# A change to a kernel

A Trainium2 kernel in Tile. Each change is traced through the code before it is run; then its result is given, and at the end why.

## The inputs

From the reference program:

~~~python
D_MODEL = 1024
BATCH = 1
SEQ = 512
DEPTH = 2
DEC_BATCH = 1
DEC_SEQ = 256
PAST_LEN = 128
GRID_W = 64
HEAD_DIM = 64
NA_HEADS = 8
NA_WIDTH = NA_HEADS * HEAD_DIM
NA_WIN_H_MAX = 8
NA_WIN_W = 16
GQA_Q_HEADS = 8
GQA_KV_HEADS = 2
GQA_Q_WIDTH = GQA_Q_HEADS * HEAD_DIM
GQA_KV_WIDTH = GQA_KV_HEADS * HEAD_DIM
ROPE_AXIS_DIM = HEAD_DIM // 2
ROPE_THETA = 10000.0
Q_BLOCK = 128
EPS = 1e-6
IN_SPLITS = (NA_WIDTH, NA_WIDTH, NA_WIDTH, NA_WIDTH,
             GQA_Q_WIDTH, GQA_KV_WIDTH, GQA_KV_WIDTH, GQA_Q_WIDTH,
             D_MODEL, D_MODEL)
D_IN = sum(IN_SPLITS)
kernel_name = "hybrid_natten_gqa_axial_encoder"
_drawn_inputs = setup_inputs
def setup_inputs(seed: int = 0) -> dict:
    key = jax.random.key(seed)
    ks = jax.random.split(key, 16)
    f32 = jnp.float32
    d = D_MODEL
    nrm = lambda k, shape: jax.random.normal(k, shape, dtype=f32)
    return {
        "x_prompt": nrm(ks[0], (BATCH, SEQ, d)),
        "x_sample": nrm(ks[1], (DEC_BATCH, DEC_SEQ, d)),
        "c_prompt": nrm(ks[2], (BATCH, d)),
        "c_sample": nrm(ks[3], (DEC_BATCH, d)),
        "norm_g": 1.0 + 0.02 * nrm(ks[4], (DEPTH, d)),
        "w_ada": nrm(ks[5], (DEPTH, d, 3 * d)) * (0.5 * d ** -0.5),
        "b_ada": 0.01 * nrm(ks[6], (DEPTH, 3 * d)),
        "w_in": nrm(ks[7], (DEPTH, d, D_IN)) * d ** -0.5,
        "b_gate": 0.01 * nrm(ks[8], (DEPTH, 2 * d)),
        "rpb": 0.02 * nrm(ks[9], (DEPTH, NA_HEADS, 2 * NA_WIN_H_MAX - 1, 2 * NA_WIN_W - 1)),
        "q_norm_g": 1.0 + 0.02 * nrm(ks[10], (DEPTH, HEAD_DIM)),
        "k_norm_g": 1.0 + 0.02 * nrm(ks[11], (DEPTH, HEAD_DIM)),
        "w_pa": nrm(ks[12], (DEPTH, NA_WIDTH, d)) * NA_WIDTH ** -0.5,
        "w_pb": nrm(ks[13], (DEPTH, GQA_Q_WIDTH, d)) * GQA_Q_WIDTH ** -0.5,
        "w_out": nrm(ks[14], (DEPTH, d, d)) * d ** -0.5,
        "final_g": 1.0 + 0.02 * nrm(ks[15], (d,)),
    }
def setup_inputs(seed=0):
    import zlib
    import numpy as np
    out = dict(_drawn_inputs(seed))
    spreads = {}
    factors = {'norm_g': 8.0,
     'b_ada': 8.0,
     'b_gate': 8.0,
     'rpb': 8.0,
     'q_norm_g': 8.0,
     'k_norm_g': 8.0,
     'final_g': 2.847}
    for name, (base, spread) in spreads.items():
        noise = np.random.default_rng([zlib.crc32(name.encode()), seed]).standard_normal(out[name].shape)
        drawn = base * np.exp(spread * noise) if base else spread * noise
        out[name] = __import__('jax').numpy.asarray(drawn.astype(out[name].dtype))
    for name, factor in factors.items():
        out[name] = (out[name] * factor).astype(out[name].dtype)
    return out
~~~

## The kernel

This version passes the check below. Parts that the changes do not touch are left out, as marked.

~~~python
from contextlib import ExitStack
import concourse.bass as bass
import concourse.tile as tile
from concourse import mybir
from concourse._compat import with_exitstack
F32 = mybir.dt.float32
F32R = mybir.dt.float32r
BF16 = mybir.dt.bfloat16
I32 = mybir.dt.int32
AF = mybir.ActivationFunctionType
ALU = mybir.AluOpType
AX = mybir.AxisListType
D = 1024
KC = 8
NP = 512
NS = 256
NT = NP + NS
DEPTH = 2
EPS = 1e-6
# ... lines 20 to 22 left out
def trunk(ctx: ExitStack, tc: tile.TileContext, xT, wst, wad, vec, gain, trig, mask, eye, rpb, yT):
    nc = tc.nc
    A, V, G, T, S = nc.scalar, nc.vector, nc.gpsimd, nc.tensor, nc.sync
    const = ctx.enter_context(tc.tile_pool(name="const", bufs=1))
    hidp = ctx.enter_context(tc.tile_pool(name="hidp", bufs=1))
    wp = ctx.enter_context(tc.tile_pool(name="wp", bufs=2))
    vp = ctx.enter_context(tc.tile_pool(name="vp", bufs=2))
    genp = ctx.enter_context(tc.tile_pool(name="genp", bufs=1))
    ppool = ctx.enter_context(tc.tile_pool(name="ppool", bufs=4))
    ptp = ctx.enter_context(tc.tile_pool(name="ptp", bufs=2))
    up = ctx.enter_context(tc.tile_pool(name="up", bufs=1))
    bmp = ctx.enter_context(tc.tile_pool(name="bmp", bufs=2))
    smp = ctx.enter_context(tc.tile_pool(name="smp", bufs=6))
    drp = ctx.enter_context(tc.tile_pool(name="drp", bufs=1, space=bass.MemoryType.DRAM))
    ps_acc = ctx.enter_context(tc.tile_pool(name="ps_acc", bufs=3, space=bass.MemoryType.PSUM))
    ps_s = ctx.enter_context(tc.tile_pool(name="ps_s", bufs=2, space=bass.MemoryType.PSUM))
    ps_t = ctx.enter_context(tc.tile_pool(name="ps_t", bufs=2, space=bass.MemoryType.PSUM))
    ps_o = ctx.enter_context(tc.tile_pool(name="ps_o", bufs=1, space=bass.MemoryType.PSUM))
    ident = const.tile([128, 128], F32, name="ident")
    ones = const.tile([128, 128], F32, name="ones")
    masks = const.tile([128, 4, 256], BF16, name="masks")
# ... lines 44 to 47 left out
    ada_t = {}
# ... lines 49 to 59 left out
    v_fg = vecs[:, 112:120]
    def pitch(ap):
        return ap.ap[0]
    def mm(out, lhsT, rhs, start, stop):
        T.matmul(out=out, lhsT=lhsT, rhs=rhs, start=start, stop=stop, skip_group_check=True)
    free = [f"g{i}" for i in range(NGEN)]
    owner = {}
    def galloc(shape, dtype, name):
        tag = free.pop(0)
        t = genp.tile(shape, dtype, tag=tag, name=name)
        owner[id(t)] = (tag, t)
        return t
    def gfree(t):
        tag, _ = owner.pop(id(t))
        free.append(tag)
    step_no = [0]
    later = {}
# ... lines 77 to 82 stand in the diff
    def defer(k, fn):
        later.setdefault(step_no[0] + k, []).append(fn)
    def run_later():
        for fn in later.pop(step_no[0], []):
            fn()
    def slot_one():
        for fn in slots.pop(0):
            fn()
    def step(fn):
# ... lines 92 to 97 stand in the diff
                credit[0] -= 1.0
                slot_one()
        else:
            credit[0] = 0.0
        if side:
            scredit[0] += srate[0]
# ... lines 104 to 108 left out
    def side_one():
        for fn in side.pop(0):
            fn()
    def flush_later():
        while later:
            step_no[0] += 1
            run_later()
    raws = {}
    wts = {}
    n_half = wst.shape[0]
    loaded = [0]
    def w_load(upto):
        while loaded[0] < min(upto, n_half):
            i = loaded[0]
            r = wp.tile([128, 1024], F32, tag="raw", name="raw")
            S.dma_start(out=r, in_=wst[i])
            raws[i] = r
            loaded[0] += 1
# ... lines 127 to 143 left out
                wp.tile([128, 8, 256], F32R, tag="whi", name="whi"),
                wp.tile([128, 8, 256], F32R, tag="wlo", name="wlo"),
            )
        hi, lo = wts[name]
        r = raws.pop(i)
        rv = r.rearrange("p (k n) -> p k n", k=4)
        h = hi[:, 4 * k:4 * k + 4, :]
        A.activation(out=h, in_=rv, func=AF.Copy)
        V.tensor_sub(out=lo[:, 4 * k:4 * k + 4, :], in0=rv, in1=h.bitcast(F32))
        done_split[0] += 1
        w_load(i + 3)
    def need_split(name):
        a, n = chunk_of[name]
        while done_split[0] < a + n:
            split_one()
    def ahead(name, at):
        a, n = chunk_of[name]
        nxt = a + n
        if done_split[0] <= nxt + 1 and done_split[0] >= nxt and nxt < len(splits):
            nm = splits[nxt][0]
            nn = chunk_of[nm][1]
# ... lines 165 to 205 stand in the diff
        a = smp.tile([128, n], F32, tag=f"na{n}", name="na", bufs=1)
        V.tensor_scalar(out=y.bitcast(I32), in0=x.bitcast(I32), scalar1=1, scalar2=None,
                        op0=ALU.logical_shift_right)
        V.tensor_scalar(out=y.bitcast(I32), in0=y.bitcast(I32), scalar1=-1, scalar2=0x5F3759DF,
                        op0=ALU.mult, op1=ALU.add)
        for _ in range(3):
            V.scalar_tensor_tensor(out=a, in0=y, scalar=-0.5, in1=y, op0=ALU.mult, op1=ALU.mult)
# ... lines 213 to 245 stand in the diff
        key = ("shift", "a", "gate")[sec]
        dst = ada_t[l, key]
        cols, n = ada_cols.pop((l, sec))
        if n == 4:
            V.tensor_add(out=ada_sc, in0=cols[:, :, 0:2], in1=cols[:, :, 2:4])
            src = ada_sc
        else:
            src = cols[:, :, 0:2]
# ... lines 254 to 257 left out
        V.tensor_add(out=ada_sc, in0=src, in1=b)
# ... lines 259 to 265 left out
        A.activation(out=rows[0:n, :], in_=acc[0:n, :], func=AF.Copy)
# ... lines 267 to 274 left out
        V.tensor_copy(out=cols[:, 2 * i:2 * i + 2, 0:n], in_=pt[:, :, 0:n])
        if i == 3:
            ada_fin(l, sec)
    def ada_slots(l, sec, split, alloc, free_, ahead_):
        out = [[] for _ in range(16 + ahead_ + 4)]
        raw = {}
        hl = {}
        cell = {}
# ... lines 283 to 315 left out
        for k in range(16):
# ... lines 317 to 320 left out
            if k % 4 == 3:
                out[k + ahead_ + 1].append(lambda k=k: rows_(k // 4))
                out[k + ahead_ + 2].append(lambda k=k: col_(k // 4))
        return out
    def pool_alloc(kind, shape, dtype):
        if kind == "raw":
            return ppool.tile(shape, dtype, tag="p", name="adaraw")
# ... lines 328 to 356 stand in the diff
                        cur[b] = ps_acc.tile([128, 2, 256], F32, tag="acc", name="acct")
                    i = 2 * b + j // 2
                    for k in range(4 * (j % 2), 4 * (j % 2) + 4):
# ... lines 360 to 382 stand in the diff
                    def f(g=g, m=m, k0=k0, kk=kk):
# ... lines 384 to 406 stand in the diff
        base = v4[:, tiles]
        off = base.offset
# ... lines 409 to 411 left out
        src = acc.rearrange("p t (r e d) -> p (t r) e d", e=2, d=64)
        A.activation(out=hi_o, in_=src, func=AF.Copy)
        V.tensor_sub(out=lo_o, in0=src, in1=hi_o.bitcast(F32))
    def evac_q(Q, hp, src, sl, fold=False, scale=0.125):
# ... lines 416 to 434 left out
        A.activation(out=h, in_=src[p0:p0 + 64], func=AF.Copy)
        A.activation(out=Kh[p1:p1 + 64, sl], in_=src[p0:p0 + 64], func=AF.Copy)
        V.tensor_sub(out=Kl[p0:p0 + 64, sl], in0=src[p0:p0 + 64], in1=h.bitcast(F32))
        V.tensor_sub(out=Kl[p1:p1 + 64, sl], in0=src[p0:p0 + 64], in1=h.bitcast(F32))
    def evac_o(dst, hp, op, o, n):
        p0 = 64 * hp
        p1 = 64 - p0
        tmp = smp.tile([128, NP], F32, tag="otmp", name="otmp", bufs=1)
        A.activation(out=tmp[p0:p0 + 64, 0:n], in_=op[p1:p1 + 64, 0:n], func=AF.Copy, scale=0.5)
        V.scalar_tensor_tensor(out=dst[p0:p0 + 64, o:o + n], in0=op[p0:p0 + 64, 0:n], scalar=0.5,
                               in1=tmp[p0:p0 + 64, 0:n], op0=ALU.mult, op1=ALU.add)
    def evac_pt(t):
        h = ptp.tile([128, 2, 256], F32R, tag="pth", name="pth")
        lo = ptp.tile([128, 2, 256], F32R, tag="ptl", name="ptl")
        A.activation(out=h, in_=t, func=AF.Copy)
        V.tensor_sub(out=lo, in0=t, in1=h.bitcast(F32))
# ... lines 451 to 454 left out
        S.dma_start(out=U[:, 0:473], in_=bass.AP(base.tensor, base.offset + 236, [[15, 16], [1, 8], [1, 473]]))
        S.dma_start(out=U[:, 474:474 + 709], in_=bass.AP(base.tensor, base.offset, [[15, 32], [1, 4], [1, 709]]))
        bm = bmp.tile([128, 4, 256], F32, tag="bm", name="bm")
        pp = pitch(U)
        def pv(kc0, nk):
            return bass.AP(U.tensor, U.offset + 472 - 15 * kc0, [pp, [-15, nk], [-1, 8]])
# ... lines 461 to 469 left out
        G.tensor_copy(out=bm[:, 2, 160:256], in_=masks[:, 2, 160:256])
        add(bm[:, 3, 96:256], masks[:, 3, 96:256], sv(0, 40), 4)
        G.tensor_copy(out=bm[:, 3, 0:96], in_=masks[:, 3, 0:96])
        return bm
    def na_slots(l, h, base, Q, Kh, Kl, v4, dst, on_done, first):
        st = {}
        hp = h % 2
        hi4 = h % 4
        def at(k, fn):
            while len(slots_abs) <= base + k:
                slots_abs.append([])
            slots_abs[base + k].append(fn)
# ... lines 482 to 496 left out
        def bias_max(u):
            sp = st.pop(("s", u))
            P = ppool.tile([128, 2, 256], F32, tag="p", name="p")
            ss = smp.tile([128, 8], F32, tag="ss", name="ss")
            bm = st["bm"]
# ... lines 502 to 505 left out
            st["p", u] = (P, ss)
        def exps(u):
            P, ss = st["p", u]
            for j in range(2):
                A.activation(out=P[:, j, :], in_=P[:, j, :], func=AF.Exp, scale=-1.0,
                             bias=ss[:, j:j + 1], accum_out=ss[:, 2 + j:3 + j])
# ... lines 512 to 520 stand in the diff
            t = ps_t.tile([128, 2, 256], F32, tag="t", name="tp")
            if w == 2:
                for b in range(2):
                    for j in range(2):
                        T.transpose(t[:, b, 128 * j:128 * j + 128], p_of(4 + j, b), ident)
            else:
                for q in range(2):
                    blk = 2 * w + q
                    if blk in (0, 3):
                        src = p_of(0, 0 if blk == 0 else 1)
                        o = t[:, q, :]
                        T.transpose(bass.AP(o.tensor, o.offset, [pitch(o), [192, 2], [1, 64]]), src, ident)
                        T.transpose(t[:, q, 64:192], p_of(1 if blk == 0 else 3, 0 if blk == 0 else 1), ident)
                    else:
                        T.transpose(t[:, q, 0:128], p_of(blk, 1), ident)
                        T.transpose(t[:, q, 128:256], p_of(blk + 1, 0), ident)
            st["t", w] = t
        def ev(w):
            st["pt", w] = evac_pt(st.pop(("t", w)))
# ... lines 540 to 564 left out
        for u in range(3):
            at(u, lambda u=u: scores(u))
            at(u + 1, lambda u=u: bias_max(u))
            at(u + 2, lambda u=u: exps(u))
            at(u + 3, lambda u=u: norm(u))
        at(3, on_done)
        at(6, lambda: trans(0))
# ... lines 572 to 583 stand in the diff
        vi = 2 * (h // 4) + hp
        def at(k, fn):
            while len(slots_abs) <= base + k:
                slots_abs.append([])
            slots_abs[base + k].append(fn)
# ... lines 589 to 602 left out
            ss = smp.tile([128, 8], F32, tag="ss", name="gss")
# ... lines 604 to 609 left out
        def exps(i):
            sp, ss = st["s", i]
            P = ppool.tile([128, 512], F32, tag="p", name="gp")
            if i < 4:
                A.activation(out=P, in_=sp, func=AF.Exp, bias=ss[:, 0:1], accum_out=ss[:, 2:3])
            else:
                for j in range(2):
                    A.activation(out=P[:, 256 * j:256 * j + 256], in_=sp[:, 256 * j:256 * j + 256], func=AF.Exp,
                                 bias=ss[:, j:j + 1], accum_out=ss[:, 2 + j:3 + j])
            st["p", i] = P
        def norm(i):
            _, ss = st.pop(("s", i))
            P = st["p", i]
# ... lines 623 to 631 stand in the diff
                for j in range(2):
                    if half < 2:
                        b = 2 * w + q
                        src = st["p", 2 * half + j][:, 128 * b:128 * b + 128]
                    else:
                        src = st["p", 4][:, 256 * j + 128 * q:256 * j + 128 * q + 128]
                    T.transpose(t[:, q, 128 * j:128 * j + 128], src, ident)
            st["t", half, w] = t
        def ev(half, w):
            st["pt", half, w] = evac_pt(st.pop(("t", half, w)))
        def pv(half):
            o = ps_o.tile([128, NP], F32, tag="o", name="go")
            nb = 4 if half < 2 else 2
            n = 0
            for b in range(nb):
                for pt in st["pt", half, b // 2]:
                    mm(o[:, 0:256], vg[:, (b if half < 2 else 4 + b), vi, :], pt[:, b % 2, :], n == 0, n == 2 * nb - 1)
                    n += 1
# ... lines 650 to 677 stand in the diff
        n = len(slots_abs) if upto is None else min(upto, len(slots_abs))
        while pushed[0] < n:
            slots.append(slots_abs[pushed[0]])
            pushed[0] += 1
    pushed = [0]
    order = []
    for l in range(DEPTH):
        order += [("va", l, 0), ("va", l, 1)]
        order += [("pair", l, p) for p in range(4)]
        order += [("qb", l, 0), ("qb", l, 1), ("kvb", l)]
        order += [("za", l, 0), ("za", l, 1)]
        for i in range(4):
            order += [("ga", l, i), ("pa", l, i)]
# ... lines 691 to 697 stand in the diff
    todo = list(order)
    def nxt(name):
        assert todo.pop(0) == name, name
    with tc.manual_schedule():
        A.dma_start(out=vecs, in_=vec)
# ... lines 703 to 711 stand in the diff
        V.tensor_scalar(out=cs, in0=u, scalar1=0.5, scalar2=None, op0=ALU.mult)
        c4 = cst[:, 0:32].rearrange("p (k f) -> p k f", f=4)
        csv = cs.rearrange("p (k g) -> p k g", g=2)
# ... lines 715 to 722 stand in the diff
            start[i + 16] += sl
        k = 0
# ... lines 725 to 757 stand in the diff
            slot_base = 0
            for p in range(4):
                nxt(("pair", l, p))
                Qs = [galloc([128, NT], F32R, "Q") for _ in range(2)]
                Khs = [galloc([128, NT], F32R, "Kh") for _ in range(2)]
                Kls = [galloc([128, NT], F32R, "Kl") for _ in range(2)]
# ... lines 764 to 788 left out
            for w in range(2):
                tb = galloc([128, 6, 2, 64], F32, "tab")
                for s in range(2):
                    V.tensor_mul(out=tb[:, :, s, :], in0=tr[:, :, s, :],
                                 in1=gn[:, 2 * w + s].unsqueeze(1).to_broadcast([128, 6, 64]))
                tabs.append(tb)
            gfree(gn)
            gfree(tr)
            GQ = [None] * 8
# ... lines 798 to 827 stand in the diff
                V.tensor_scalar(out=ss, in0=ss, scalar1=1.0 / 64, scalar2=EPS, op0=ALU.mult, op1=ALU.add)
# ... lines 829 to 840 stand in the diff
                cell = {}
                token_chunk(("qb", l, i), lambda b, acc: rope_evac(4, tabs[0], cell, b, acc))
                def fin():
                    cell["o"] = rope_finish(4, cell)
                def tr_(pr):
                    Qs = [galloc([128, NT], F32R, "GQ") for _ in range(2)]
# ... lines 847 to 950 left out
            merged = {}
            rate[0] = len(slots) / 60.0
            for br, (gk, pk) in enumerate((("ga", "pa"), ("gb", "pb"))):
                if br == 1:
                    while slots:
                        slot_one()
                    rate[0] = 1.0
# ... lines 958 to 964 stand in the diff
                    nxt((gk, l, i))
                    ths = {}
                    def gev(m, g, ps, i=i, ths=ths):
                        c, n = RNG[g]
# ... lines 969 to 971 left out
                        A.activation(out=ths[m][:, c:c + n], in_=ps, func=AF.Tanh, scale=0.5,
                                     bias=bgh[:, bc:bc + 1])
                    feat_chunk((gk, l, i), hid, KC, gev)
                    nxt((pk, l, i))
                    def yev(m, g, ps, i=i, ths=ths):
# ... lines 977 to 981 left out
                        if g == 1:
                            if br == 0:
                                mrg[k] = t
                            else:
                                def fin():
# ... lines 987 to 997 stand in the diff
                                    gfree(t)
                                    merged[k] = (hi, lo)
                                defer(1 + m, fin)
                    feat_chunk((pk, l, i), oaz, 4, yev)
                flush_later()
# ... lines 1003 to 1054 stand in the diff
    f = np.float32
    g = {k: np.asarray(v) for k, v in inputs.items()}
    def to_T(x, rows):
        cols = x.shape[0] // rows
        return x.reshape(rows, cols, D).transpose(1, 0, 2).reshape(rows * cols, D).T
    xT = np.concatenate([to_T(g["x_prompt"][0], 8), to_T(g["x_sample"][0], 4)], axis=1)
    w_in, w_ada = g["w_in"], g["w_ada"]
    offs = np.cumsum([0, 512, 512, 512, 512, 512, 128, 128, 512, 1024, 1024])
    qa, ka, va, za, qb, kb, vb, zb, ga, gb = [slice(offs[i], offs[i + 1]) for i in range(10)]
# ... lines 1064 to 1070 left out
    def cols(w, sl, i, n=256):
        return w[:, sl][:, n * i:n * i + n]
    st = []
    for l in range(DEPTH):
# ... lines 1075 to 1088 left out
            st += halves(cols(w, zb, i))
        for i in range(4):
            st += halves(cols(w, gb, i))
# ... lines 1092 to 1097 stand in the diff
        return v.reshape(-1, 128).T
    c = np.stack([g["c_prompt"][0], g["c_sample"][0]])
    cT = c.reshape(2, 8, 128).transpose(2, 1, 0).reshape(128, 16)
    vec = np.concatenate(
        [cT] + [col(g["norm_g"][l]) for l in range(DEPTH)] + [col(g["b_ada"][l]) for l in range(DEPTH)]
# ... lines 1103 to 1115 left out
    NEG = -1e30
    mask = np.full((128, 4, 256), NEG, dtype=f)
# ... lines 1118 to 1130 left out
    mask = mask.astype(ml_dtypes.bfloat16)
# ... lines 1132 to 1138 left out
def kernel(**inputs):
# ... lines 1140 to 1144 left out
    args = [
        nc.dram_tensor(f"in_{n}", arrays[n].shape, mybir.dt.from_np(arrays[n].dtype), kind="ExternalInput").ap()
        for n in _INS
    ]
    args.append(nc.dram_tensor("out_y", (D, NT), F32, kind="ExternalOutput").ap())
# ... lines 1150 to 1157 left out
~~~

## The check

Each version is built for the chip and then run in the instruction-level simulator with its race detector on. The run must end, and the outputs must be finite and agree with the reference within bounds. A version can fail by a data race, a semaphore race, a deadlock, NaN or inf, wrong values, a read of memory that it has not written, or a refusal by the build. The simulator fills memory that was never written with NaN and refuses most reads of bytes that still belong to an earlier tile. Tile gives a tile its slot at its first write; tiles of one tag take their slots in the order in which the code first writes them, while other ready work may be reordered; a deadlock over slots is found when the kernel is built. The race detector takes semaphore waits and drains, with what follows from them, as order. Queue order serves between TensorE's matmuls and transposes, except in the row-tile case below; on another engine it does not order a compute instruction's write after an earlier compute instruction's read, whatever the distance. It also counts as data races, when nothing orders them, two engines on one PSUM bank and 32-partition quadrant, reads included; two matmuls from different row tiles of one tiling mode into one bank and quadrant; and two Pool instructions in which different Q7 cores both read or both write the same 16 partitions, the cores being counted from each operand's start partition. A wait on an engine's compute instruction covers its earlier compute instructions. Most reads of SBUF or PSUM bytes last written under another tensor's name are refused, padding included.

## Change 1, to the kernel above

~~~diff
--- before.py
+++ after.py
@@ -77,6 +77,7 @@
     slots = []
     credit = [0.0]
     rate = [1.0]
+    chain = []
     side = []
     scredit = [0.0]
     srate = [0.5]
@@ -92,6 +93,9 @@
         fn()
         step_no[0] += 1
         run_later()
+        if chain:
+            for g_ in chain.pop(0):
+                g_()
         if slots:
             credit[0] += rate[0]
             while credit[0] >= 1.0 and slots:
@@ -165,41 +169,64 @@
             if done_split[0] < nxt + nn:
                 split_one()
     hid = {}
-    def make_hid(l, xs):
-        rb = rms_bc(xs)
-        pend = []
+    RNG = ((0, NP), (NP, NS))
+    def hid_k(l, g, k, x, rb, st):
+        o, n = RNG[g]
+        hi = hidp.tile([128, n], F32R, tag=f"hh{g}{k}", name=f"hh{g}{k}")
+        lo = hidp.tile([128, n], F32R, tag=f"hl{g}{k}", name=f"hl{g}{k}")
+        t1 = galloc([128, n], F32, "t1")
+        V.scalar_tensor_tensor(out=t1, in0=x, scalar=ada_t[l, "a"][:, k, g:g + 1],
+                               in1=rb, op0=ALU.mult, op1=ALU.mult)
+        A.activation(out=hi, in_=t1, func=AF.Identity, bias=ada_t[l, "shift"][:, k, g:g + 1])
+        hid[g, k] = (hi, lo)
+        st[k] = t1
+    def hid_lo(l, g, k, st):
+        t1 = st.pop(k)
+        hi, lo = hid[g, k]
+        V.scalar_tensor_tensor(out=lo, in0=t1, scalar=ada_t[l, "shift"][:, k, g:g + 1],
+                               in1=hi.bitcast(F32), op0=ALU.add, op1=ALU.subtract)
+        gfree(t1)
+    def hid_chain(l, g, xs):
+        cell = {}
+        st = {}
+        out = rms_chain(g, cell)
+        for k in range(KC + 1):
+            p = []
+            if k < KC:
+                p.append(lambda k=k: hid_k(l, g, k, xs[g][k], cell["rb"], st))
+            if k:
+                p.append(lambda k=k: hid_lo(l, g, k - 1, st))
+            out.append(p)
+        return out
+    def out_chain(g, xs):
+        cell = {}
+        o, n = RNG[g]
+        out = rms_chain(g, cell)
+        def piece(k):
+            y = galloc([128, n], F32, "y")
+            V.scalar_tensor_tensor(out=y, in0=xs[g][k], scalar=v_fg[:, k:k + 1],
+                                   in1=cell["rb"], op0=ALU.mult, op1=ALU.mult)
+            S.dma_start(out=yT[128 * k:128 * k + 128, o:o + n], in_=y)
+            gfree(y)
         for k in range(KC):
-            x = xs[k]
-            hi = hidp.tile([128, NT], F32R, tag=f"hh{k}", name=f"hh{k}")
-            lo = hidp.tile([128, NT], F32R, tag=f"hl{k}", name=f"hl{k}")
-            t1 = galloc([128, NT], F32, "t1")
-            for g, (o, n) in enumerate(((0, NP), (NP, NS))):
-                V.scalar_tensor_tensor(
-                    out=t1[:, o:o + n], in0=x[:, o:o + n], scalar=ada_t[l, "a"][:, k, g:g + 1],
-                    in1=rb[g], op0=ALU.mult, op1=ALU.mult)
-                A.activation(out=hi[:, o:o + n], in_=t1[:, o:o + n], func=AF.Identity,
-                             bias=ada_t[l, "shift"][:, k, g:g + 1])
-            pend.append((k, t1, hi, lo))
-            if len(pend) > 1:
-                hid_lo(l, *pend.pop(0))
-            hid[k] = (hi, lo)
-        hid_lo(l, *pend.pop(0))
-    def hid_lo(l, k, t1, hi, lo):
-        for g, (o, n) in enumerate(((0, NP), (NP, NS))):
-            V.scalar_tensor_tensor(
-                out=lo[:, o:o + n], in0=t1[:, o:o + n], scalar=ada_t[l, "shift"][:, k, g:g + 1],
-                in1=hi[:, o:o + n].bitcast(F32), op0=ALU.add, op1=ALU.subtract)
-        gfree(t1)
-    sq_state = {}
-    def sumsq_add(k, x):
+            out.append([lambda k=k: piece(k)])
+        return out
+    def x_tiles(name):
+        xp = [vp.tile([128, 4, NP], F32, tag="v", name=name) for _ in range(2)]
+        xq = [galloc([128, 3, NS], F32, name + "s") for _ in range(3)]
+        return {0: [xp[k // 4][:, k % 4, :] for k in range(KC)],
+                1: [xq[k // 3][:, k % 3, :] for k in range(KC)]}, xq
+    ssq = {}
+    def sumsq_add(k, x, g):
+        o, n = RNG[g]
         if k == 0:
-            a = galloc([128, NT], F32, "ssq")
-            sq_state["a"] = a
+            a = galloc([128, n], F32, "ssq")
+            ssq[g] = a
             A.activation(out=a, in_=x, func=AF.Square)
         else:
-            q = galloc([128, NT], F32, "sq")
+            q = galloc([128, n], F32, "sq")
             A.activation(out=q, in_=x, func=AF.Square)
-            V.tensor_add(out=sq_state["a"], in0=sq_state["a"], in1=q)
+            V.tensor_add(out=ssq[g], in0=ssq[g], in1=q)
             gfree(q)
     def newton(x, n):
         y = smp.tile([128, n], F32, tag=f"ny{n}", name="ny", bufs=1)
@@ -213,33 +240,27 @@
             V.tensor_mul(out=a, in0=a, in1=x)
             V.scalar_tensor_tensor(out=y, in0=a, scalar=1.5, in1=y, op0=ALU.add, op1=ALU.mult)
         return y
-    fill = []
-    def filler(n):
-        for _ in range(n):
-            if fill:
-                for fn in fill.pop(0):
-                    fn()
-    def rms_bc(xs):
-        acc = sq_state.pop("a")
-        filler(3)
-        ps = ps_t.tile([128, 6], F32, tag="t", name="ssps")
-        for i in range(6):
-            mm(ps[:, i:i + 1], acc[:, 128 * i:128 * i + 128], ones[:, 0:1], i == 0, i == 5)
-        filler(5)
-        ms = smp.tile([128, 6], F32, tag="ms", name="ms")
-        V.tensor_scalar(out=ms, in0=ps, scalar1=1.0 / D, scalar2=EPS, op0=ALU.mult, op1=ALU.add)
-        gfree(acc)
-        r = newton(ms, 6)
-        dg = galloc([128, 6, 128], F32, "dg")
-        rb = [ps_s.tile([128, NP], F32, tag="s", name="rbp"), ps_s.tile([128, NS], F32, tag="s", name="rbs")]
-        V.tensor_mul(out=dg, in0=ident.unsqueeze(1).to_broadcast([128, 6, 128]),
-                     in1=r.unsqueeze(2).to_broadcast([128, 6, 128]))
-        filler(3)
-        for i in range(6):
-            o = rb[0][:, 128 * i:128 * i + 128] if i < 4 else rb[1][:, 128 * i - 512:128 * i - 384]
-            mm(o, ones, dg[:, i, :], i in (0, 4), i in (3, 5))
-        gfree(dg)
-        return rb
+    def rms_chain(g, cell):
+        o, n = RNG[g]
+        nt = n // 128
+        def a_():
+            acc = ssq.pop(g)
+            ps = ps_t.tile([128, nt], F32, tag="t", name="ssps")
+            for i in range(nt):
+                mm(ps[:, i:i + 1], acc[:, 128 * i:128 * i + 128], ones[:, 0:1], i == 0, i == nt - 1)
+            gfree(acc)
+            cell["ps"] = ps
+        def b_():
+            ms = smp.tile([128, nt], F32, tag="ms", name="ms")
+            V.tensor_scalar(out=ms, in0=cell["ps"], scalar1=1.0 / D, scalar2=EPS, op0=ALU.mult, op1=ALU.add)
+            cell["r"] = newton(ms, nt)
+        def c_():
+            rb = ps_s.tile([128, n], F32, tag="s", name="rb")
+            r = cell["r"]
+            for i in range(nt):
+                mm(rb[:, 128 * i:128 * i + 128], r[:, i:i + 1].to_broadcast([128, 128]), ident, i == 0, i == nt - 1)
+            cell["rb"] = rb
+        return [[a_], [b_], [c_]]
     ada_idx = {}
     ada_cols = {}
     def ada_fin(l, sec):
@@ -328,29 +349,33 @@
         return ptp.tile(shape, dtype, tag="pth" if kind == "hi" else "ptl", name="adasplit")
     def gen_alloc(kind, shape, dtype):
         return galloc(shape, dtype, "ada" + kind)
-    def token_chunk(name, evac, kouter=False):
+    def token_chunk(name, evac, banks=(0, 1, 2), kouter=False, keep=False):
         need_split(name)
-        hi, lo = wts.pop(name)
+        hi, lo = wts[name]
+        if not keep:
+            wts.pop(name)
         def mms(out, i, k, st):
-            hh, hl = hid[k]
+            hh, hl = hid[i // 4, k]
+            i = i % 4
             sl = slice(128 * i, 128 * i + 128)
             mm(out, hh[:, sl], hi[:, k, :], st, False)
             mm(out, hh[:, sl], lo[:, k, :], False, False)
             mm(out, hl[:, sl], hi[:, k, :], False, k == KC - 1)
         if kouter:
-            accs = [ps_acc.tile([128, 2, 256], F32, tag="acc", name="acct") for _ in range(3)]
+            accs = {b: ps_acc.tile([128, 2, 256], F32, tag="acc", name="acct") for b in banks}
             for k in range(KC):
                 def f(k=k):
-                    for i in range(6):
-                        mms(accs[i // 2][:, i % 2, :], i, k, k == 0 and i % 2 == 0)
-                        if k == KC - 1 and i % 2 == 1:
-                            evac(i // 2, accs[i // 2])
+                    for b in banks:
+                        for j in range(2):
+                            mms(accs[b][:, j, :], 2 * b + j, k, k == 0 and j == 0)
+                        if k == KC - 1:
+                            evac(b, accs[b])
                     if k in (2, 4):
                         ahead(name, k)
                 step(f)
             return
         cur = {}
-        for b in range(3):
+        for b in banks:
             for j in range(4):
                 def f(b=b, j=j):
                     if j == 0:
@@ -360,23 +385,29 @@
                         mms(cur[b][:, j // 2, :], i, k, k == 0 and j == 0)
                     if j == 3:
                         defer(2, lambda: evac(b, cur[b]))
-                    if b == 0 and j == 2 or b == 1 and j == 1:
+                    if b == banks[0] and j == 2 or b == banks[1 % len(banks)] and j == (1 if len(banks) > 1 else 3):
                         ahead(name, j)
                 step(f)
-    def feat_chunk(name, src, nk, evac, ksteps=2):
+    def feat_chunk(name, src, nk, evac, ksteps=2, groups=(0, 1), keep=False, sep=False):
         need_split(name)
-        hi, lo = wts.pop(name)
+        hi, lo = wts[name]
+        if not keep:
+            wts.pop(name)
         cur = {}
         per = ksteps
         def mms(out, m, g, k, st):
-            xh, xl = src[k]
-            sl = slice(0, NP) if g == 0 else slice(NP, NT)
+            if src is hid:
+                xh, xl = hid[g, k]
+                sl = slice(0, RNG[g][1])
+            else:
+                xh, xl = src[k]
+                sl = slice(0, NP) if g == 0 else slice(NP, NT)
             ms = slice(128 * m, 128 * m + 128)
             mm(out, hi[:, k, ms], xh[:, sl], st, False)
             mm(out, hi[:, k, ms], xl[:, sl], False, False)
             mm(out, lo[:, k, ms], xh[:, sl], False, k == nk - 1)
         cnt = [0]
-        for g in range(2):
+        for g in groups:
             for m in range(2):
                 kk = per * (1 + g)
                 for k0 in range(0, nk, kk):
@@ -384,23 +415,26 @@
                         if k0 == 0:
                             if g == 0:
                                 cur[m, 0] = ps_acc.tile([128, NP], F32, tag="acc", name="accp")
+                            elif sep:
+                                cur[m, 1] = ps_acc.tile([128, NS], F32, tag="acc", name="accs")
                             elif m == 0:
                                 s_ = ps_acc.tile([128, 2, NS], F32, tag="acc", name="accs")
                                 cur[0, 1] = s_[:, 0, :]
                                 cur[1, 1] = s_[:, 1, :]
                         for k in range(k0, k0 + kk):
-                            mms(cur[m, g], m, g, k, k == 0 and (g == 0 or m == 0))
+                            mms(cur[m, g], m, g, k, k == 0 and (g == 0 or sep or m == 0))
                         if k0 + kk == nk:
                             if g == 0:
                                 defer(2, lambda: evac(m, 0, cur[m, 0]))
+                            elif sep:
+                                defer(2 if m == 0 else 1, lambda: evac(m, 1, cur[m, 1]))
                             elif m == 1:
                                 defer(2, lambda: evac(0, 1, cur[0, 1]))
                                 defer(2, lambda: evac(1, 1, cur[1, 1]))
                         cnt[0] += 1
-                        if cnt[0] in (3, 6):
+                        if cnt[0] in ((3, 6) if len(groups) == 2 else (3, 5) if groups[0] == 0 else (2, 3)):
                             ahead(name, k0)
                     step(f)
-    RNG = ((0, NP), (NP, NS))
     def evac_v(v4, b, acc):
         tiles = slice(2 * b, 2 * b + 2)
         vv = v4[:, tiles].rearrange("p t (r e) (u d) -> p (t r) (e u) d", e=2, u=2)
@@ -512,9 +546,7 @@
         def norm(u):
             P, ss = st["p", u]
             V.reciprocal(out=ss[:, 4:6], in_=ss[:, 2:4])
-            for j in range(2):
-                V.tensor_scalar(out=P[:, j, :], in0=P[:, j, :], scalar1=ss[:, 4 + j:5 + j], scalar2=None,
-                                op0=ALU.mult)
+            G.tensor_mul(out=P, in0=P, in1=ss[:, 4:6].unsqueeze(2).to_broadcast([128, 2, 256]))
         def p_of(i, b):
             return st["p", i // 2][0][:, i % 2, 128 * b:128 * b + 128]
         def trans(w):
@@ -572,12 +604,12 @@
         at(7, lambda: ev(0))
         at(7, lambda: trans(1))
         at(8, lambda: ev(1))
-        at(9, pv_p)
-        at(9, lambda: trans(2))
-        at(10, lambda: evac_o(dst, hp, st.pop("o"), 0, NP))
-        at(10, lambda: ev(2))
-        at(12, pv_s)
-        at(13, lambda: evac_o(dst, hp, st.pop("o"), NP, NS))
+        at(10, pv_p)
+        at(10, lambda: trans(2))
+        at(11, lambda: evac_o(dst, hp, st.pop("o"), 0, NP))
+        at(11, lambda: ev(2))
+        at(13, pv_s)
+        at(14, lambda: evac_o(dst, hp, st.pop("o"), NP, NS))
     def gqa_slots(base, h, Q, Kh, Kl, vg, dst, on_done):
         st = {}
         hp = h % 2
@@ -623,9 +655,8 @@
             n = 1 if i < 4 else 2
             w = 512 // n
             V.reciprocal(out=ss[:, 4:4 + n], in_=ss[:, 2:2 + n])
-            for j in range(n):
-                V.tensor_scalar(out=P[:, w * j:w * j + w], in0=P[:, w * j:w * j + w],
-                                scalar1=ss[:, 4 + j:5 + j], scalar2=None, op0=ALU.mult)
+            pv_ = P.rearrange("p (a b) -> p a b", a=n)
+            G.tensor_mul(out=pv_, in0=pv_, in1=ss[:, 4:4 + n].unsqueeze(2).to_broadcast([128, n, w]))
         def trans(half, w):
             t = ps_t.tile([128, 2, 256], F32, tag="t", name="gtp")
             for q in range(2):
@@ -650,28 +681,28 @@
             st["o", half] = o
         def ov(half):
             evac_o(dst, hp, st.pop(("o", half)), 256 * half, 256)
-        for i, k in enumerate((0, 1, 2, 3, 8)):
+        for i, k in enumerate((0, 2, 4, 6, 8)):
             at(k, lambda i=i: scores(i))
             at(k + 1, lambda i=i: rowmax(i))
             at(k + 2, lambda i=i: exps(i))
             at(k + 3, lambda i=i: norm(i))
-        at(10, on_done)
-        at(6, lambda: trans(0, 0))
-        at(7, lambda: ev(0, 0))
-        at(7, lambda: trans(0, 1))
-        at(8, lambda: ev(0, 1))
-        at(9, lambda: pv(0))
-        at(10, lambda: ov(0))
-        at(9, lambda: trans(1, 0))
-        at(10, lambda: ev(1, 0))
-        at(10, lambda: trans(1, 1))
-        at(11, lambda: ev(1, 1))
-        at(13, lambda: pv(1))
-        at(14, lambda: ov(1))
-        at(13, lambda: trans(2, 0))
-        at(14, lambda: ev(2, 0))
-        at(16, lambda: pv(2))
-        at(17, lambda: ov(2))
+        at(9, on_done)
+        at(7, lambda: trans(0, 0))
+        at(8, lambda: ev(0, 0))
+        at(8, lambda: trans(0, 1))
+        at(9, lambda: ev(0, 1))
+        at(11, lambda: pv(0))
+        at(12, lambda: ov(0))
+        at(11, lambda: trans(1, 0))
+        at(12, lambda: ev(1, 0))
+        at(12, lambda: trans(1, 1))
+        at(13, lambda: ev(1, 1))
+        at(15, lambda: pv(1))
+        at(16, lambda: ov(1))
+        at(15, lambda: trans(2, 0))
+        at(16, lambda: ev(2, 0))
+        at(18, lambda: pv(2))
+        at(19, lambda: ov(2))
     bms = {}
     slots_abs = []
     def push_slots(upto=None):
@@ -691,7 +722,7 @@
         order += [("zb", l, 0), ("zb", l, 1)]
         for i in range(4):
             order += [("gb", l, i), ("pb", l, i)]
-        order += [("wo", l, i) for i in range(4)]
+        order += [("wo", l, i) for i in range(4)] + [("wor", l, i) for i in range(2)]
     for nm in order:
         plan_chunk(nm, 1 if nm[0] in ("pa", "pb") else 2)
     assert pos[0] == n_half, (pos[0], n_half)
@@ -703,9 +734,10 @@
         A.dma_start(out=ident, in_=eye)
         V.memset(ones, 1.0)
         V.memset(cst.bitcast(F32), 0.0)
-        xs_tiles = [vp.tile([128, 4, NT], F32, tag="v", name="x0") for _ in range(2)]
-        xs = [xs_tiles[k // 4][:, k % 4, :] for k in range(KC)]
-        A.dma_start(out=masks, in_=mask)
+        xs, x_s = x_tiles("x0")
+        for i in range(2):
+            for k in range(4 * i, 4 * i + 4):
+                A.dma_start(out=xs[0][k], in_=xT[128 * k:128 * k + 128, 0:NP])
         th, u, cs = csil[:, 0], csil[:, 1], csil[:, 2]
         A.activation(out=th, in_=v_c(), func=AF.Tanh, scale=0.5)
         V.scalar_tensor_tensor(out=u, in0=th, scalar=1.0, in1=v_c(), op0=ALU.add, op1=ALU.mult)
@@ -715,8 +747,8 @@
         V.tensor_copy(out=c4[:, :, 0:2], in_=csv)
         V.tensor_sub(out=c4[:, :, 2:4], in0=csv, in1=c4[:, :, 0:2].bitcast(F32))
         V.tensor_scalar(out=bgh, in0=vecs[:, 80:112], scalar1=0.5, scalar2=None, op0=ALU.mult)
-        start = ada_slots(0, 1, False, gen_alloc, gfree, 8)
-        more = ada_slots(0, 0, False, gen_alloc, gfree, 8)
+        start = ada_slots(0, 1, True, gen_alloc, gfree, 6)
+        more = ada_slots(0, 0, True, gen_alloc, gfree, 6)
         for i, sl in enumerate(more):
             while len(start) <= i + 16:
                 start.append([])
@@ -725,33 +757,49 @@
         for i, sl in enumerate(start):
             for fn in sl:
                 fn()
-            if i == 4:
-                A.dma_start(out=xs_tiles[0], in_=xT[0:512].rearrange("(k p) n -> p k n", p=128))
-            if i == 12:
-                A.dma_start(out=xs_tiles[1], in_=xT[512:1024].rearrange("(k p) n -> p k n", p=128))
-            if i >= 14 and i % 2 == 0 and k < KC:
-                sumsq_add(k, xs[k])
+            if i >= 4 and i % 2 == 0 and k < KC:
+                sumsq_add(k, xs[0][k], 0)
                 k += 1
+        w_load(2)
+        for k in range(KC):
+            A.dma_start(out=xs[1][k], in_=xT[128 * k:128 * k + 128, NP:NT])
+        A.dma_start(out=masks, in_=mask)
+        need_split(("va", 0, 0))
+        hc = hid_chain(0, 0, xs)
+        for sl in hc[0:5]:
+            for fn in sl:
+                fn()
+        chain.extend(hc[5:])
         side.extend(ada_slots(0, 2, True, pool_alloc, lambda t: None, 3))
+        srate[0] = 0.7
         xd = None
         for l in range(DEPTH):
-            w_load(1)
-            need_split(("va", l, 0))
-            make_hid(l, xs)
-            while fill:
-                filler(1)
             v4s = {}
-            def va(i, kouter):
+            def va(i):
                 nxt(("va", l, i))
                 cell = {}
                 def evv(b, acc):
                     if not cell:
                         cell[0] = vp.tile([128, 6, 4, 128], F32R, tag="v", name="v4")
+                        v4s[i] = cell[0]
                     evac_v(cell[0], b, acc)
-                token_chunk(("va", l, i), evv, kouter)
-                v4s[i] = cell[0]
-            va(0, True)
-            va(1, False)
+                return evv
+            e0 = va(0)
+            if l == 0:
+                token_chunk(("va", l, 0), e0, banks=(0, 1), kouter=True, keep=True)
+                for k in range(KC):
+                    sumsq_add(k, xs[1][k], 1)
+                for sl in hid_chain(0, 1, xs):
+                    for fn in sl:
+                        fn()
+            else:
+                token_chunk(("va", l, 0), e0, banks=(0, 1), keep=True)
+            for t_ in x_s:
+                gfree(t_)
+            token_chunk(("va", l, 0), e0, banks=(2,))
+            e1 = va(1)
+            token_chunk(("va", l, 1), e1)
+            flush_later()
             oa = {}
             slots_abs.clear()
             pushed[0] = 0
@@ -798,30 +846,22 @@
             GK = []
             def rope_evac(nh, tab, cell, b, acc):
                 w = 64 * nh
-                src = acc[:, :, 0:w].rearrange("p t (h d) -> p t h d", d=64)
+                src = acc[:, :, 0:w]
                 if not cell:
-                    cell["r"] = [galloc([128, 3, 256], F32, "rr") for _ in range(2 if nh == 4 else 1)]
+                    cell["r"] = [galloc([128, 2, w], F32, "rr") for _ in range(3)]
                     cell["ss"] = smp.tile([128, 6, nh], F32, tag=f"qss{nh}", name="qss", bufs=2)
-                r, ss = cell["r"], cell["ss"]
-                t1 = galloc([128, 2, nh, 64], F32, "rt1")
-                t2 = galloc([128, 2, nh, 64], F32, "rt2")
+                r, ss = cell["r"][b], cell["ss"]
                 sq = galloc([128, 2, nh, 64], F32, "rsq")
-                A.activation(out=sq, in_=src, func=AF.Square)
-                for j in range(2):
-                    i = 2 * b + j
-                    cb = tab[:, i, 0, :].unsqueeze(1).to_broadcast([128, nh, 64])
-                    V.tensor_mul(out=t1[:, j], in0=src[:, j], in1=cb)
-                    for e in range(2):
-                        sb = tab[:, i, 1, 32 * e:32 * e + 32].unsqueeze(1).to_broadcast([128, nh, 32])
-                        V.tensor_mul(out=t2[:, j, :, 32 * e:32 * e + 32], in0=src[:, j, :, 32 - 32 * e:64 - 32 * e],
-                                     in1=sb)
-                    per = 256 // w * 3
-                    dst = r[i // 3][:, i % 3, :] if nh == 4 else r[0][:, i // 2, w * (i % 2):w * (i % 2) + w]
-                    G.tensor_add(out=dst, in0=t1[:, j].rearrange("p h d -> p (h d)"),
-                                 in1=t2[:, j].rearrange("p h d -> p (h d)"))
+                A.activation(out=sq, in_=src.rearrange("p t (h d) -> p t h d", d=64), func=AF.Square)
+                A.activation(out=r, in_=src, func=AF.Copy)
                 V.tensor_reduce(out=ss[:, 2 * b:2 * b + 2, :], in_=sq, axis=AX.X, op=ALU.add)
-                gfree(t1)
-                gfree(t2)
+                rv = r.rearrange("p t (h d) -> p t h d", d=64)
+                for e in range(2):
+                    sb = tab[:, 2 * b:2 * b + 2, 1, 32 * e:32 * e + 32].unsqueeze(2).to_broadcast([128, 2, nh, 32])
+                    G.tensor_mul(out=sq[:, :, :, 32 * e:32 * e + 32], in0=rv[:, :, :, 32 - 32 * e:64 - 32 * e], in1=sb)
+                cb = tab[:, 2 * b:2 * b + 2, 0, :].unsqueeze(2).to_broadcast([128, 2, nh, 64])
+                G.tensor_mul(out=rv, in0=rv, in1=cb)
+                G.tensor_add(out=rv, in0=rv, in1=sq)
                 gfree(sq)
             def rope_finish(nh, cell):
                 r, ss = cell["r"], cell["ss"]
@@ -829,12 +869,10 @@
                 y = newton(ss.rearrange("p t h -> p (t h)"), 6 * nh)
                 yv = y.rearrange("p (t h) -> p t h", h=nh)
                 out = []
-                for i in range(6):
-                    w = 64 * nh
-                    dst = r[i // 3][:, i % 3, :] if nh == 4 else r[0][:, i // 2, w * (i % 2):w * (i % 2) + w]
-                    dv = dst.rearrange("p (h d) -> p h d", d=64)
-                    V.tensor_mul(out=dv, in0=dv, in1=yv[:, i, :].unsqueeze(2).to_broadcast([128, nh, 64]))
-                    out.append(dst)
+                for b in range(3):
+                    rv = r[b].rearrange("p t (h d) -> p t h d", d=64)
+                    V.tensor_mul(out=rv, in0=rv, in1=yv[:, 2 * b:2 * b + 2, :].unsqueeze(3).to_broadcast([128, 2, nh, 64]))
+                    out += [r[b][:, 0, :], r[b][:, 1, :]]
                 return out
             def qb(i):
                 nxt(("qb", l, i))
@@ -958,7 +996,7 @@
                     oaz = {}
                     zchunk("zb", ob, None)
                     if l + 1 < DEPTH:
-                        for s_ in (1, 0):
+                        for s_ in (1, 0, 2):
                             side.extend(ada_slots(l + 1, s_, True, pool_alloc, lambda t: None, 3))
                         srate[0] = len(side) / 100.0
                 for i in range(4):
@@ -987,11 +1025,14 @@
                                     a = mrg.pop(k)
                                     G.tensor_add(out=t, in0=t, in1=a)
                                     gfree(a)
-                                    if k >= 6:
-                                        hi = hidp.tile([128, NT], F32R, tag=f"hh{k}", name="mh")
-                                        lo = hidp.tile([128, NT], F32R, tag=f"hl{k}", name="ml")
+                                    if k == 6:
+                                        hi = bmp.tile([128, NT], F32R, tag="bm", name="mh")
+                                        lo = bmp.tile([128, NT], F32R, tag="bm", name="ml")
                                     else:
-                                        hi = galloc([128, NT], F32R, "mh")
+                                        if k == 7:
+                                            hi = up.tile([128, NT], F32R, tag="u", name="mh")
+                                        else:
+                                            hi = galloc([128, NT], F32R, "mh")
                                         lo = galloc([128, NT], F32R, "ml")
                                     A.activation(out=hi, in_=t, func=AF.Copy)
                                     V.tensor_sub(out=lo, in0=t, in1=hi.bitcast(F32))
@@ -1003,52 +1044,58 @@
                 for hi, lo in oaz.values():
                     gfree(hi)
                     gfree(lo)
-            xn_tiles = [vp.tile([128, 4, NT], F32, tag="v", name="xn") for _ in range(2)]
-            xn = [xn_tiles[k // 4][:, k % 4, :] for k in range(KC)]
+            xn, x_s = x_tiles("xn")
             xdn = drp.tile([D, NT], F32, name=f"xd{l}")
             xsrc = xT if l == 0 else xd
             res = {}
-            def ld(k):
-                if k < KC:
-                    res[k] = galloc([128, NT], F32, "res")
-                    S.dma_start(out=res[k], in_=xsrc[128 * k:128 * k + 128, :])
+            seq = [(k, 0) for k in range(KC)] + [(k, 1) for k in (4, 5, 6, 7, 0, 1, 2, 3)]
+            pos_of = {kg: (n if n < KC else n - KC) for n, kg in enumerate(seq)}
+            def ld(n):
+                if n < len(seq):
+                    k, g = seq[n]
+                    c, w = RNG[g]
+                    res[k, g] = galloc([128, w], F32, "res")
+                    S.dma_start(out=res[k, g], in_=xsrc[128 * k:128 * k + 128, c:c + w])
             ld(0)
             ld(1)
+            def wev(m, g, ps, i):
+                c, n = RNG[g]
+                k = 2 * i + m
+                V.scalar_tensor_tensor(out=xn[g][k], in0=ps, scalar=ada_t[l, "gate"][:, k, g:g + 1],
+                                       in1=res[k, g], op0=ALU.mult, op1=ALU.add)
+                gfree(res.pop((k, g)))
+                sumsq_add(pos_of[k, g], xn[g][k], g)
+                if l + 1 < DEPTH:
+                    S.dma_start(out=xdn[128 * k:128 * k + 128, c:c + n], in_=xn[g][k])
+                ld(pos_of[k, g] + 2 + 8 * g)
             for i in range(4):
                 nxt(("wo", l, i))
-                def wev(m, g, ps, i=i):
-                    c, n = RNG[g]
-                    k = 2 * i + m
-                    V.scalar_tensor_tensor(out=xn[k][:, c:c + n], in0=ps, scalar=ada_t[l, "gate"][:, k, g:g + 1],
-                                           in1=res[k][:, c:c + n], op0=ALU.mult, op1=ALU.add)
-                    if g == 1:
-                        gfree(res.pop(k))
-                        sumsq_add(k, xn[k])
-                        if l + 1 < DEPTH:
-                            S.dma_start(out=xdn[128 * k:128 * k + 128, :], in_=xn[k])
-                        ld(k + 2)
-                feat_chunk(("wo", l, i), merged, KC, wev)
+                feat_chunk(("wo", l, i), merged, KC, lambda m, g, ps, i=i: wev(m, g, ps, i), groups=(0,),
+                           keep=i >= 2)
+            def post_p():
+                chain.extend(hid_chain(l + 1, 0, xn) if l + 1 < DEPTH else out_chain(0, xn))
+            defer(3, post_p)
+            for i in (2, 3, 0, 1):
+                nm = ("wo" if i >= 2 else "wor", l, i)
+                if i < 2:
+                    nxt(nm)
+                feat_chunk(nm, merged, KC, lambda m, g, ps, i=i: wev(m, g, ps, i), groups=(1,), sep=True)
+            while side:
+                side_one()
             flush_later()
+            while chain:
+                for fn in chain.pop(0):
+                    fn()
             for k, (hi, lo) in merged.items():
                 if k < 6:
                     gfree(hi)
+                if k != 6:
                     gfree(lo)
-            while side:
-                side_one()
-            if l + 1 < DEPTH:
-                fill.extend(ada_slots(l + 1, 2, False, gen_alloc, gfree, 10))
-                for _ in range(10):
-                    filler(1)
             xs = xn
             xd = xdn
-        rb = rms_bc(xs)
-        for k in range(KC):
-            y = galloc([128, NT], F32, "y")
-            for g, (c, n) in enumerate(RNG):
-                V.scalar_tensor_tensor(out=y[:, c:c + n], in0=xs[k][:, c:c + n], scalar=v_fg[:, k:k + 1],
-                                       in1=rb[g], op0=ALU.mult, op1=ALU.mult)
-            S.dma_start(out=yT[128 * k:128 * k + 128, :], in_=y)
-            gfree(y)
+            for sl in (hid_chain(l + 1, 1, xn) if l + 1 < DEPTH else out_chain(1, xn)):
+                for fn in sl:
+                    fn()
 def _layout(inputs):
     import ml_dtypes
     import numpy as np
@@ -1092,6 +1139,7 @@
             st += halves(g["w_pb"][l][:, 256 * i:256 * i + 256])
         for i in range(4):
             st += halves(g["w_out"][l][:, 256 * i:256 * i + 256])
+        st += st[-8:-4]
     wst = np.stack(st)
     wad = w_ada.reshape(DEPTH, 4, 2, 128, 3, 4, 256).transpose(0, 4, 5, 1, 3, 2, 6).reshape(DEPTH, 3, 16, 128, 2, 256)
     def col(v):
~~~

### Trace

1. Hunks in order.
- `chain` list, one entry popped per `step`.
- `hid` is keyed by (g, k), with hidp tags `hh{g}{k}` and `hl{g}{k}`; `x_tiles` takes two "v" tiles and three generic tiles; `ssq` is kept per group.
- `rms_chain` takes tag "t" for `ps` and tag "s" for `rb`, with a broadcast `lhsT`.
- `token_chunk` gains `banks` and `keep`; `feat_chunk` gains `groups`, `keep`, `sep`, and new `ahead` counts.
- The multiply in both `norm` functions moves to Pool; the attention slots are retimed.
- `order` gains `wor`; the prologue is rearranged; the `va` chunk is split by banks.
- `rope_evac` copies PSUM to SBUF and rotates on Pool.
- `merged` k=6 goes to bmp and k=7 hi goes to up.
- The `wo` phase does g=0 for i=0..3, then g=1 for 2, 3, 0, 1. `_layout` repeats four halves.

2. Does the pipelined hid chain for layer 0 keep ahead of its readers? `hc` has 3 + 9 = 12 entries. `hc[0:5]` issues a_, b_, c_, hid_k(0), then hid_k(1) with hid_lo(0). Step k=0 reads hid[0,0], and after it the chain issues hid_k(2) and hid_lo(1). Step 1 reads hid[0,1], whose halves are both written. After step 6 the ninth hid entry issues hid_lo(7), and step 7 reads hid[0,7]. Every read is preceded by its write. In step 7 `evac` first takes a "v" slot, and by then both x tiles have had their last reads issued by hid_k(3) and hid_k(7).

3. Are the token indices sound? `hid[i // 4, k]` with `i % 4`: b=0,1 give i=0..3 in group 0. b=2 gives i=4,5, so group 1 with columns 0..255 of a 256-wide tile. In range.

4. Group 1 in layer 0: `sumsq_add(k, xs[1][k], 1)` runs, then the whole chain, before `gfree(t_)` and before bank 2. In layer 1 the previous iteration's tail runs `hid_chain(l+1, 1, xn)`. Both precede the bank 2 reads.

5. Operand legality. `G.tensor_mul(out=P, in0=P, in1=ss...)` touches SBUF only, as do Pool's `rv` and `sq`, because `A.activation(out=r, in_=src, func=AF.Copy)` brings the data out of PSUM first. The Trainium skill's PSUM page bars Pool from PSUM, and none of these operands lies there. In hid_k only `rb` is in PSUM, which is one PSUM input for Vector.

6. Sums of squares and residuals. The last g=0 step of wo3 runs with step_no = n, so its evac falls at n+2. `defer(3, post_p)` is called with step_no n+1 and falls at n+4, so ssq[0] is complete at a_. For g=1 with `sep`, m=0 is deferred by 2 to n+2 and m=1, whose last step is two later, by 1 to n+3. `pos_of` for (4,1) is 0, so ssq[1] is created first. `ld(pos + 2 + 8*g)` for (6,0) asks for n=8, which is (4,1); that one is loaded before use.

7. Weight halves. `order` adds two `wor` chunks of two halves per layer, and `st += st[-8:-4]` repeats the halves of wo0 and wo1. The total agrees with the `pos[0] == n_half` assertion.

8. Weight slots. Split pairs come from `wp.tile([128, 8, 256], F32R, tag="whi", name="whi")` and likewise "wlo", in `wp` with `bufs=2`. How many pairs are alive at once? For va0 with keep=True: va0 is kept and `ahead` at k=2 and k=4 splits va1, so two pairs. The bank 2 call finds done_split = nxt+2, and `done_split[0] <= nxt + 1` is false. That place closes.

9. The wo phase, g=0. During wo0 `ahead` splits wo1, and during wo1 it splits wo2. During wo2 (`keep=i >= 2`, so kept) it splits wo3 into the slot of wo1, whose matmuls are all issued. Live pairs: wo2 and wo3, which is both slots.

10. wo3, g=0, is also kept. With ksteps=2 there are 4 steps per m, 8 in all. The calls come at `cnt[0] in (3, 5)`, since `groups[0] == 0`. At cnt=3: `nxt = a + n` is the first half of `("wor", l, 0)`, because `order` places wor right after wo3. done_split equals nxt, so both bounds hold, and `done_split[0] < nxt + nn` holds with nn=2. `split_one()` runs and needs a third whi/wlo pair. Its first write, `A.activation(out=h, in_=rv, func=AF.Copy)`, falls to the slot of wo2.

11. Is wo2 finished by then? No. The later loop `for i in (2, 3, 0, 1)` begins with `nm = ("wo", l, 2)`, groups=(1,), and reads the same `hi, lo = wts[name]`. Those matmuls are written after the split. So the Activation write of wor0's hi must wait for wo2's g=1 matmuls.

12. Can those matmuls run ahead on their own queue? After the blocked Activation write comes `V.tensor_sub(out=lo[...], in0=rv, in1=h.bitcast(F32))`, which reads the blocked h, so Vector stops too. Behind it on Vector stands `wev` for wo3 m=0 and m=1. `ps_acc` has 3 slots: wo3 m=0 takes one, wo3 m=1 the second, wo2 g=1 m=0 the third. wo2 g=1 m=1 then needs the slot of wo3 m=0, which only the `wev` on Vector frees. wo2's m=1 matmuls must finish before the whi slot is released. The cycle is: whi slot → wo2 g=1 m=1 matmul → acc slot → wev on Vector → tensor_sub → h on Activation → whi slot. Even if wev could pass, a slot handed over at first write while its holder has later reads in written order under `tc.manual_schedule()` is already a slot deadlock.

13. Could a left-out line spare it? Lines 127 to 143 hold the start of `split_one`. The pair's tag and pool are printed without a `bufs` override, and `ahead` has no test for kept names in its printed body. The wts entries of wo2 and wo3 have different names from wor0, so no reuse follows from what is printed.

14. Remaining places. In k=7 `merged`, lo is generic and freed under `k != 6`, hi under `k < 6`; owners match. The count of generic tags depends on NGEN, which is left out. Retimed gqa slots: norm(3) at 9 precedes trans(1,0) at 11 and norm(4) at 11 precedes trans(2,0) at 15. Norm(1) at 5 precedes trans(0,0) at 7.

15. Weighing. The arithmetic, indices and operands hold up where they are printed. The one fault is on every schedule: three live weight-split pairs in a two-slot pool, first met in layer 0 during wo3's group 0, where wor0 is split while wo2 is still to be read. The forecast is a slot deadlock, found when the kernel is built.

Verdict before the run: it deadlocks (chance of passing: 6 in 100).

### Result

The version deadlocked.

~~~text
DeadlockException: Deadlock detected!
Tile whi_7126 (needed by I-7128, InstActivation from kernel.py::155) is waiting for a slot of tag 'whi' (without tag= or offset=, a tile's tag is its name) of pool 'wp' (bufs=2); all of that tag's slots are held by whi_6875, whi_7019.
Tile raw_7130 (needed by I-7131, InstDMACopy from kernel.py::128) is waiting for a slot of tag 'raw' (without tag= or offset=, a tile's tag is its name) of pool 'wp' (bufs=2); all of that tag's slots are held by raw_7023, raw_7052.
Tile accs_7206 (needed by I-7207, InstMatmult from kernel.py::64) is waiting for a slot of tag 'acc' of pool 'ps_acc' (bufs=3); all of that tag's slots are held by accp_7093, accp_7138, accs_7174.
If the tiles on a line above must be live at the same time, raise bufs= for their tag or give some of them another tag.
  line 1198, in kernel: with tile.TileContext(nc) as tc:
~~~

## Trying a fix

Step 10 found this, in ahead during group 0 of wo3. Tile whi_7126, first written by I-7128, is wor0's, and whi_6875 and whi_7019 are the kept wo2 and wo3. raw_7130 and accs_7206 stall behind it. A repair must delay that early split.

~~~diff
--- before.py
+++ after.py
@@ -167,5 +167,5 @@
             nm = splits[nxt][0]
             nn = chunk_of[nm][1]
-            if done_split[0] < nxt + nn:
+            if done_split[0] < nxt + nn and (nm in wts or len(wts) < 2):
                 split_one()
     hid = {}
~~~

During group 0 of wo3, wts holds wo2 and wo3, so wor0 is refused. In group 1 wo3 has been popped, and the calls at counts 2 and 3 split both halves of wor0 into wo2's slot, whose readers are already written. The second halves of wo3 and va1 still pass through nm in wts. No tile is added. The risk is a race or wrong value in the second layer or the output chains, which the deadlock hid. Chance of passing: 75 in 100.

The patched version passed the check.

The run confirms that the build, race detector and bounds now accept the whole change; the patched version was not run on a chip. The patch cures the fault and keeps every hunk, giving up only the wor0 prefetch in wo3's group 0. The cause's "A repair must delay that early split" is too strong: a third slot for `whi` and `wlo` would also break the wait, if SBUF has room, which no run tested.

## Why change 1 failed

The deciding rule comes from the message and the code: a tile needs a free slot at its first write, and the queues keep the written order here. Before the change each chunk took its pair out of `wts` as it began, so only the current chunk and the next had pairs, which two slots hold. `keep` added a pair that outlives its chunk, while `ahead` still counted only halves already split.

On a chip. The build stops while the instructions are being ordered, so no program exists and nothing reaches a chip.

The trace in hindsight. Steps 9 to 12 decided it: two slots, wo2 and wo3 both kept, wor0 split at the third of eight steps, and the acc cycle with three slots. The message shows the two waits that the trace named, on whi and acc, and a third on raw, which the trace left out.

Step 12 has a false sentence: a slot handed over while its holder has later reads "is already a slot deadlock". Later reads of the holder only make the new write wait; a deadlock needs those reads to depend on that write, as they do here through the blocked queues. Vector is not the only such queue. Had `wev` alone passed, the `a_` matmuls that `post_p` puts before wo2's last m=1 matmuls would still wait on TensorE for squares that stand behind the blocked Activation write. Step 15 repeats the slip when it puts the fault "on every schedule": the deadlock needs the written queue order.

Step 13 left open what lines 127 to 143 might hold; the message settles that doubt, naming tag whi with bufs=2. The conclusions of steps 2 to 8 and 14 fit the patched version's pass.

To carry over. When a change keeps weight tiles for a second pass, count the live tiles of the tag at every prefetch between the two passes. If the count exceeds `bufs`, follow whether the holder's last reads depend, through accumulator slots and queue order, on the waiting write.
